# A change to a kernel

A Trainium2 kernel in Tile. Each change is traced through the code before it is run; then its result is given, and at the end why.

## The inputs

From the reference program:

~~~python
D_MODEL = 1024
BATCH = 1
SEQ = 256
DEPTH = 2
GRID_W = 64
CTX_LEN = 256
ATT_HEADS = 8
ATT_HEAD_DIM = 64
ATT_QK_DIM = ATT_HEADS * 2 * ATT_HEAD_DIM
ATT_V_DIM = ATT_HEADS * 2 * ATT_HEAD_DIM
Q_BLOCK = 128
ROPE_BASE = 10000.0
ROPE_PAIRS = ATT_HEAD_DIM // 4
SSD_D_INNER = 2 * D_MODEL
SSD_HEAD_DIM = 64
SSD_HEADS = SSD_D_INNER // SSD_HEAD_DIM
SSD_GROUPS = 8
SSD_STATE = 128
SSD_CONV = 5
SSD_CHUNK = 128
SSD_CONV_DIM = SSD_D_INNER + 2 * SSD_GROUPS * SSD_STATE
D_FF = 4 * D_MODEL
N_BRANCH = 2
N_MOD = 6
IN_DIM = 2 * ATT_QK_DIM + ATT_V_DIM + SSD_D_INNER + SSD_CONV_DIM + 2 * SSD_HEADS + N_BRANCH * D_MODEL
kernel_name = 'hybrid_diffattn_ssd_dit_trunk'
~~~

The reference program's inputs, by name, type and shape:

~~~text
x: float32 [1, 256, 1024]
c: float32 [1, 1024]
ctx: float32 [1, 256, 1024]
c_ctx: float32 [1024]
ada_w: float32 [2, 1024, 6144]
ada_b: float32 [2, 6144]
norm_mix_g: float32 [2, 1024]
w_in: float32 [2, 1024, 11328]
conv_w: float32 [2, 5, 4096]
conv_b: float32 [2, 4096]
dt_bias_f: float32 [2, 32]
dt_bias_b: float32 [2, 32]
a_log_f: float32 [2, 32]
a_log_b: float32 [2, 32]
ssd_d: float32 [2, 32]
ssd_norm_g: float32 [2, 2048]
lambda_q1: float32 [2, 64]
lambda_k1: float32 [2, 64]
lambda_q2: float32 [2, 64]
lambda_k2: float32 [2, 64]
attn_subln_g: float32 [2, 128]
w_attn_o: float32 [2, 1024, 1024]
w_ssd_o: float32 [2, 2048, 1024]
w_out: float32 [2, 1024, 1024]
norm_mlp_g: float32 [2, 1024]
w_mlp1: float32 [2, 1024, 4096]
w_mlp2: float32 [2, 4096, 1024]
final_norm_g: float32 [1024]
~~~

## The kernel

This version passes the check below. Parts that the changes do not touch are left out, as marked.

~~~python
import math
from contextlib import ExitStack, nullcontext
import numpy as np
import concourse.bass as bass
import concourse.tile as tile
from concourse import mybir
from concourse._compat import with_exitstack
F32 = mybir.dt.float32
F32R = mybir.dt.float32r
BF16 = mybir.dt.bfloat16
I32 = mybir.dt.int32
AF = mybir.ActivationFunctionType
ALU = mybir.AluOpType
AX = mybir.AxisListType
PSUM = bass.MemoryType.PSUM
DRAM = bass.MemoryType.DRAM
P = 128
D = 1024
KD = D // P
SEQ = 256
TOK = 512
NT = 4
DEPTH = 2
G = 8
HPG = 4
HD = 64
KF = 4
NV = 8 + 8 + 16 + 160 + 32 + 16 + 1 + 48
VB = 288
EARLY = (0, 1, 2, 8, "c", "x", 3, "x", 5, 9, 6, -1, 10, -2, 11, -3, 7, 4, -4, 12, -5, 13, -6, 14, -7, 15, -8)
POOLF = ((6, 0), (6, 1), (7, 0), (7, 1))
HDVE = ((6, 1), (7, 0), (7, 1))
LATER = (((6, 0), (9, 1), (10, 0), (10, 1), (-5, 0), (-5, 1)), ((6, 1), (11, 0), (11, 1), (4, 0)), ((7, 0), (4, 1), (12, 0), (-6, 0), (12, 1)),
         ((7, 1), (13, 0), (-7, 0), (13, 1), (-6, 1)), ((14, 0), (14, 1)), ((15, 0), (15, 1), (-7, 1)), (), ())
@with_exitstack
def trunk(ctx, tc, x_in, c_in, c_col, ada_w, wt, wb, pv, rows, consts, fin_g, out):
    nc = tc.nc
    V, A, PE, GP = nc.vector, nc.scalar, nc.tensor, nc.gpsimd
    pool = lambda name, bufs=1, **kw: ctx.enter_context(tc.tile_pool(name=name, bufs=bufs, **kw))
    cp = pool("cp")
    wp = pool("wp")
    hp = pool("hp")
    sp = pool("sp")
    dp = pool("dp", space=DRAM)
    pp = pool("pp", bufs=3, space=PSUM)
    pm = pool("pm", bufs=5, space=PSUM)
    onecol = cp.tile([P, 1], F32, name="onecol")
    V.memset(onecol, 1.0)
    cact_d = dp.tile([P, 2, D], F32, name="cact_d")
    modcs = []
    for l in range(DEPTH):
        modcs.append(cp.tile([P, 48, 2], F32, name=f"modc{l}"))
    def S_tile(i, n=TOK):
        return sp.tile([P, n], F32, tag=f"S{i}", name=f"S{i}")
    def raw_tile(src, n):
        raw = wp.tile([P, n], F32, tag="raw", name="raw", bufs=3)
        nc.sync.dma_start(raw, src)
        return raw
    def load_w(src, n=D, split=False):
        raw = raw_tile(src, n)
        hi = wp.tile([P, n], F32R, tag="whi", name="whi", bufs=3)
        A.copy(hi, raw)
        lo = wp.tile([P, n], F32R, tag="wlo", name="wlo", bufs=3)
        m = n // 2 if split else n
        GP.tensor_sub(lo[:, :m], raw[:, :m], hi[:, :m].bitcast(F32))
        if split:
            V.tensor_sub(lo[:, m:], raw[:, m:], hi[:, m:].bitcast(F32))
        return hi, lo
    def mm3(ps, w, xs, cols, first=True, last=True):
        hi, lo = w
        c = slice(*cols)
        nk = len(xs)
        for k, (xh, xl) in enumerate(xs):
            ks = slice(k * P, (k + 1) * P)
            PE.matmul(ps[:, c], lhsT=hi[:, ks], rhs=xh[:, c], start=first and k == 0, stop=False)
            PE.matmul(ps[:, c], lhsT=hi[:, ks], rhs=xl[:, c], start=False, stop=False)
            end = PE.matmul(ps[:, c], lhsT=lo[:, ks], rhs=xh[:, c], start=False, stop=last and k == nk - 1)
        return end
    def rsqrt_small(pl, y, x, shp):
        t = pl.tile(shp, F32, tag="nwt", name="nwt", bufs=2)
        V.tensor_scalar(t.bitcast(I32), x.bitcast(I32), 1, None, op0=ALU.logical_shift_right)
        V.tensor_scalar(y.bitcast(I32), t.bitcast(I32), -1.0, float(0x5F3759DF), op0=ALU.mult, op1=ALU.add)
        V.tensor_scalar(x, x, -0.5, None, op0=ALU.mult)
        for _ in range(3):
            V.tensor_mul(t, y, y)
            V.tensor_mul(t, t, x)
            V.scalar_tensor_tensor(out=y, in0=t, scalar=1.5, in1=y, op0=ALU.add, op1=ALU.mult)
    last_y = [None]
    def traced(engine):
        return next(i for i in reversed(nc.cur_bb.bb.instructions) if i.engine == engine)
    def behind(ins):
        return tc.issue_after(ins.ins) if ins is not None else nullcontext()
    def rstd_cols(pl, parts, T, scale, eps, table=False, mid=None, pin=None):
        nt = T // P
        pss = []
        for t in range(nt):
            pss.append(pm.tile([P, 1], F32, tag="m", name="ps_ss"))
        with behind(pin):
            for i, a in enumerate(parts):
                for t in range(nt):
                    PE.matmul(pss[t], lhsT=a[:, t * P:(t + 1) * P], rhs=onecol, start=i == 0, stop=i == len(parts) - 1)
        if mid:
            mid()
        m = pl.tile([P, nt], F32, tag="nm", name="nm", bufs=2)
        y = pl.tile([P, nt], F32, tag="ny", name="ny", bufs=2)
        for t in range(nt):
            V.tensor_scalar(m[:, t:t + 1], pss[t], scale, eps, op0=ALU.mult, op1=ALU.add)
        if table:
            r = pl.tile([P, nt], F32, tag="nr", name="nr", bufs=2)
            A.activation(r, m, AF.Sqrt)
            V.tensor_scalar(m, m, -0.5, None, op0=ALU.mult)
            V.reciprocal(y, r)
            V.tensor_mul(r, y, y)
            V.tensor_mul(r, r, m)
            last_y[0] = V.scalar_tensor_tensor(out=y, in0=r, scalar=1.5, in1=y, op0=ALU.add, op1=ALU.mult)
        else:
            rsqrt_small(pl, y, m, [P, nt])
        return y
    def rstd_rows(y, T, pin=None):
        pb = pm.tile([P, T], F32, tag="m", name="ps_bc")
        with behind(pin):
            for t in range(T // P):
                PE.matmul(pb[:, t * P:(t + 1) * P], lhsT=y[:, t:t + 1].to_broadcast([P, P]), rhs=ident,
                          start=True, stop=True)
        return pb
    def rstd_bc(pl, parts, T, scale, eps, table=False, mid=None):
        return rstd_rows(rstd_cols(pl, parts, T, scale, eps, table, mid), T)
    def sumsq(accs, src, T, f):
        if f == 0:
            A.activation(accs, src, AF.Square)
            return [accs]
        sq = t1.tile([P, T], F32, tag="ht", name="sq", bufs=3)
        A.activation(sq, src, AF.Square)
        if f == KD - 1:
            return [accs, sq]
        V.tensor_add(accs, accs, sq)
        return [accs]
    def ada(pl, ca, l, tiles, streams, split=(), load=None):
        for f in tiles:
            raw = (load or raw_tile)(ada_w[l, f], D)
            for s in streams:
                jt = "jka" if f in split else "jkv"
                junk = pl.tile([P, D], BF16, tag=jt, name=jt)
                if f in split:
                    pr = pl.tile([P, D], F32, tag="prod", name="prod", bufs=3)
                    GP.tensor_mul(pr, raw, ca[:, s, :])
                    A.activation(junk, pr, AF.Copy, scale=0.5, accum_out=modcs[l][:, f, s:s + 1])
                else:
                    V.tensor_tensor_reduce(out=junk, in0=raw, in1=ca[:, s, :], scale=0.5, scalar=0.0,
                                           op0=ALU.mult, op1=ALU.add, accum_out=modcs[l][:, f, s:s + 1])
    def ada_bias(l, f0, f1, ns):
        V.tensor_tensor(modcs[l][:, f0:f1, 0:ns], modcs[l][:, f0:f1, 0:ns],
                        pvs[l][:, 241 + f0:241 + f1].unsqueeze(2).to_broadcast([P, f1 - f0, ns]), op=ALU.add)
    def h_tiles():
        hs = []
        for k in range(KD):
            hi = hp.tile([P, TOK], F32R, tag=f"hh{k}", name=f"hh{k}")
            lo = hp.tile([P, TOK], F32R, tag=f"hl{k}", name=f"hl{k}")
            hs.append((hi, lo))
        return hs
    def norm_h(hs, xs, rb, sc, bi, s, k, dve=False):
        a, b = s * SEQ, s * SEQ + SEQ
        hi, lo = hs[k]
        t = t1.tile([P, SEQ], F32, tag="ht", name="ht", bufs=3)
        V.scalar_tensor_tensor(out=t, in0=xs[k][:, a:b], scalar=sc, in1=rb, op0=ALU.mult, op1=ALU.mult)
        if dve:
            A.activation(hi[:, a:b], t, AF.Identity, bias=bi)
            V.scalar_tensor_tensor(out=lo[:, a:b], in0=t, scalar=bi, in1=hi[:, a:b].bitcast(F32), op0=ALU.add, op1=ALU.subtract)
        else:
            A.activation(t, t, AF.Identity, bias=bi)
            A.copy(hi[:, a:b], t)
            GP.tensor_sub(lo[:, a:b], t, hi[:, a:b].bitcast(F32))
    def make_h(pl, hs, xs, rb, aff, bof, s, k):
        norm_h(hs, xs, rb, aff[:, k, s:s + 1], bof[:, k, s:s + 1], s, k)
    def affine(l, f0, g0, ns):
        a = npool.tile([P, KD, 2], F32, tag=f"aff{f0}{l}", name=f"aff{f0}{l}")
        V.scalar_tensor_tensor(out=a[:, :, 0:ns], in0=modcs[l][:, f0:f0 + 8, 0:ns], scalar=1.0,
                               in1=pvs[l][:, g0:g0 + 8].unsqueeze(2).to_broadcast([P, KD, ns]), op0=ALU.add, op1=ALU.mult)
        return a
    npool = ctx.enter_context(tc.tile_pool(name="np", bufs=1))
    cst = cp.tile([P, 8 * P + 544], F32, name="cst")
# ... lines 182 to 187 left out
    for l in range(DEPTH):
        pvs.append(cp.tile([P, NV], F32, name=f"pv{l}"))
    fing = cp.tile([P, KD], F32, name="fing")
    def load_consts():
        nc.sync.dma_start(cst[:, P:], consts[:, P:])
        nc.sync.dma_start(pvs[1], pv[1])
        nc.sync.dma_start(fing, fin_g)
    def v_mm(psv, toks, k, hi, lo, r, n):
        xh, xl = hs[k]
        for t in toks:
            ts_ = slice(t * P, (t + 1) * P)
            ps = psv[t]
            PE.matmul(ps[:, :n], lhsT=xh[:, ts_], rhs=hi[:, r], start=k == 0, stop=False)
            PE.matmul(ps[:, :n], lhsT=xl[:, ts_], rhs=hi[:, r], start=False, stop=False)
            end = PE.matmul(ps[:, :n], lhsT=xh[:, ts_], rhs=lo[:, r], start=False, stop=k == KD - 1)
        return end
    def v_ps(t):
        return pm.tile([P, TOK], F32, tag="m", name="ps_v")
    t1 = ctx.enter_context(tc.tile_pool(name="t1", bufs=1))
    first = len(nc.cur_bb.bb.instructions)
    with tc.tile_pool(name="t0", bufs=1) as t0:
        cact = t0.tile([P, 2, D], F32, name="cact")
        orow = t0.tile([1, P], F32, name="orow")
        V.memset(orow, 1.0)
        crs = []
        for s in range(2):
            cr = t0.tile([1, D], F32, name=f"cr{s}")
            nc.sync.dma_start(cr, c_in[s:s + 1, :])
            crs.append(cr)
        ccol = t0.tile([P, KD, 2], F32, name="ccol")
        nc.sync.dma_start(ccol, c_col)
        aws, wvs = {}, {}
        def early(f):
            aws[f] = t0.tile([P, D], F32, tag="eraw", name="eraw", bufs=10)
            nc.sync.dma_start(aws[f], ada_w[0, f])
        def early_w(k):
            wvs[k] = t0.tile([P, 512], F32, tag="wraw", name="wraw", bufs=6)
            nc.sync.dma_start(wvs[k], wb[0, :, k * 512:(k + 1) * 512])
        xs = []
        for i in EARLY:
            if i == "x":
                for k in range(len(xs), len(xs) + 4):
                    t = S_tile(k)
                    nc.sync.dma_start(t, x_in[:, k, :])
                    xs.append(t)
            elif i == "c":
                nc.sync.dma_start(ident, consts[:, 0:P])
# ... lines 235 to 239 left out
        ro = t0.tile([1, P], F32R, name="ro")
        A.copy(ro, orow)
        cth = t0.tile([P, KD, 2], F32, name="cth")
        warm = t0.tile([P, 1], F32, name="warm")
        pcs = []
        for s in range(2):
            for h in range(2):
                hs_ = slice(h * 512, h * 512 + 512)
                ch = t0.tile([1, 512], F32R, tag="ch", name="ch", bufs=2)
                A.copy(ch, crs[s][:, hs_])
                cl = t0.tile([1, 512], F32R, tag="cl", name="cl", bufs=2)
                V.tensor_sub(cl, crs[s][:, hs_], ch.bitcast(F32))
                pc = pm.tile([P, 512], F32, tag="m", name="ps_c")
# ... lines 253 to 259 left out
        def cact_bc(i):
            s, hs_, pc = pcs[i]
            ct = t0.tile([P, 512], F32, tag="ct", name="ct", bufs=2)
            A.activation(ct, pc, AF.Tanh, scale=0.5)
            V.scalar_tensor_tensor(out=cact[:, s, hs_], in0=ct, scalar=1.0, in1=pc, op0=ALU.add, op1=ALU.mult)
        am, prods = {}, {}
        def am_tile(f):
            if f not in am:
                am[f] = t0.tile([P, 2], F32, name=f"am{f}")
            return am[f]
        def ttr(f, s):
            junk = t0.tile([P, D], BF16, tag="jkv", name="jkv")
            V.tensor_tensor_reduce(out=junk, in0=aws[f], in1=cact[:, s, :], scale=0.5, scalar=0.0,
                                   op0=ALU.mult, op1=ALU.add, accum_out=am_tile(f)[:, s:s + 1])
        def prod(f, s):
            prods[f, s] = t0.tile([P, D], F32, tag="prod", name="prod", bufs=3)
            GP.tensor_mul(prods[f, s], aws[f], cact[:, s, :])
        def pacc(f, s):
            junk = t0.tile([P, D], BF16, tag="jka", name="jka")
            A.activation(junk, prods[f, s], AF.Copy, scale=0.5, accum_out=am_tile(f)[:, s:s + 1])
        def fix(f):
            m = am[f]
            if f < KD:
                V.tensor_scalar(m, m, ab0[:, f:f + 1], None, op0=ALU.add)
            else:
                V.tensor_scalar(m, m, ng0[:, f - KD:f - KD + 1], gb[:, f - KD:f - KD + 1], op0=ALU.mult, op1=ALU.add)
        pa = pp.tile([2, 512], F32, tag="pp", name="ps_ad")
        def shifts(q0, q1):
            for q in range(q0, q1):
                PE.matmul(pa, lhsT=ccol[:, q, :], rhs=aws[q // 2][:, (q % 2) * 512:(q % 2) * 512 + 512],
                          start=q == 0, stop=q == KD - 1)
        acc = t0.tile([P, TOK], F32, name="acc0")
        def square(k):
            if k == 0:
                A.activation(acc, xs[0], AF.Square)
            else:
                sq = t0.tile([P, TOK], F32, tag="sq", name="sq", bufs=3)
                A.activation(sq, xs[k], AF.Square)
                V.tensor_add(acc, acc, sq)
# ... lines 299 to 311 left out
        gb = t0.tile([P, KD], F32, name="gb")
        V.scalar_tensor_tensor(out=gb, in0=ab0[:, 8:16], scalar=1.0, in1=ng0, op0=ALU.add, op1=ALU.mult)
# ... lines 314 to 316 left out
        sh = t0.tile([2, 512], F32, name="sh")
        A.copy(sh, pa)
        pt = pp.tile([P, 4, 2], F32, tag="pp", name="ps_at")
        def shift_cols():
            for f in range(4):
                PE.transpose(pt[:, f, :], sh[:, f * P:(f + 1) * P], ident[0:2, 0:2])
        rb = rstd_bc(t0, [acc], TOK, 1.0 / D, 1e-6, table=True, mid=shift_cols)
        am03 = t0.tile([P, 4, 2], F32, name="am03")
        V.tensor_tensor(am03, pt, ab0[:, 0:4].unsqueeze(2).to_broadcast([P, 4, 2]), op=ALU.add)
        for f in range(4):
            am[f] = am03[:, f, :]
        rbs2 = [rb[:, 0:SEQ], rb[:, SEQ:TOK]]
        ttr(9, 0)
        hs = h_tiles()
        v0 = [v_ps(t) for t in range(NT)]
        for k in range(KD):
            hi = wp.tile([P, 512], F32R, tag="whi", name="whi", bufs=3)
            A.copy(hi, wvs[k])
            lo = wp.tile([P, 512], F32R, tag="wlo", name="wlo", bufs=3)
            GP.tensor_sub(lo, wvs[k], hi.bitcast(F32))
            for s in range(2):
                norm_h(hs, xs, rbs2[s], am[8 + k][:, s:s + 1], am[k][:, s:s + 1], s, k, dve=(k, s) in HDVE)
            v_mm(v0, range(NT), k, hi, lo, slice(0, 512), 512)
            for f, s in LATER[k]:
                if f < 0:
                    pacc(-f, s)
                elif (f, s) in POOLF:
                    prod(f, s)
                else:
                    ttr(f, s)
                if s == 1 and (f < 0 or (f, s) not in POOLF):
                    fix(abs(f))
        startup = nc.cur_bb.bb.instructions[first:]
        load_consts()
        nc.sync.dma_start(cact_d, cact)
    prev = {}
    for i in startup:
        if i.engine in prev:
            tc.add_manual_dep(i, prev[i.engine], mybir.DependencyInfo(mybir.DependencyClass.NoSync, mybir.DependencyReason.DATA),
# ... lines 356 to 359 left out
    for l in range(DEPTH):
        full = l < DEPTH - 1
        T = TOK if full else SEQ
        ntq = T // P
        chunks = (2, 3, 0, 1) if full else (0, 1)
        lam_init = 0.8 - 0.6 * math.exp(-0.3 * l)
        widx = [0]
        def next_w(split=False):
            i = widx[0]
            widx[0] += 1
            return load_w(wt[l, i], split=split)
        lay = ExitStack()
        lp = lay.enter_context(tc.tile_pool(name=f"lp{l}", bufs=1))
        pvl = pvs[l]
        nmg, nlg, sng = pvl[:, 0:8], pvl[:, 8:16], pvl[:, 16:32]
        cw, cb, dch, subg = pvl[:, 32:192], pvl[:, 192:224], pvl[:, 224:240], pvl[:, 240:241]
        modc = modcs[l]
        if l:
            x_spill = []
            for k in range(KD):
                d = dp.tile([P, T], F32, tag=f"xd{k}", name=f"xd{k}")
                nc.sync.dma_start(d, xs[k][:, :T])
                x_spill.append(d)
        ph = ExitStack()
        wk = ph.enter_context(tc.tile_pool(name=f"wk{l}", bufs=1))
        def tmp(tag="th", bufs=2, n=TOK):
            return wk.tile([P, n], F32, tag=tag, name=tag, bufs=bufs)
        after = ExitStack()
        if l == 0:
            for i in tails.values():
                if i.engine != nc.sync.engine:
                    after.enter_context(tc.issue_after(i))
        rowt = tmp("es", 4)[:, 0:384]
        nc.sync.dma_start(rowt, rows[l])
        lamp = tmp("es", 4)[:, 0:128].rearrange("p (a c) -> p a c", a=2)
        rl = rowt[:, 128:384].rearrange("p (a b c) -> p a b c", a=2, b=2)
        V.tensor_mul(lamp, rl[:, :, 0, :], rl[:, :, 1, :])
        lams = wk.tile([P, 2], F32, name="lams")
        V.tensor_reduce(lams, lamp, axis=AX.X, op=ALU.add)
        A.activation(lams, lams, AF.Exp)
        neglam = wk.tile([P, 1], F32, name="neglam")
        V.scalar_tensor_tensor(out=neglam, in0=lams[:, 1:2], scalar=-lam_init, in1=lams[:, 0:1],
                               op0=ALU.add, op1=ALU.subtract)
        subs = wk.tile([P, 1], F32, name="subs")
# ... lines 404 to 406 left out
        def vtile(t, half):
            vt[t][half] = S_tile(2 * t + half)
            return vt[t][half]
        def v_half0(toks_, after=None):
            v0 = {t: v_ps(t) for t in toks_}
            for k in range(0, KD, 2):
                hi, lo = load_w(wb[l, :, k * 512:(k + 2) * 512], split=True)
                for i in range(2):
                    end = v_mm(v0, toks_, k + i, hi, lo, slice(i * 512, i * 512 + 512), 512)
                if after:
                    after(k // 2, end)
            for t in toks_:
                A.copy(vtile(t, 0), v0[t])
        if l == 0:
            for t in range(NT):
                A.copy(vtile(t, 0), v0[t])
        else:
            n = norms[1]
            v_half0((0, 1), lambda f, end: n.cols(end) if f == 0 else n.rows(end) if f == 1 else n.make(range(4 * f - 8, 4 * f - 4)))
            v_half0((2, 3))
        for j in range(2):
            psv = {t: (pm if t % 2 else pp).tile([P, TOK], F32, tag="m" if t % 2 else "pp", name="ps_v") for t in range(NT)}
            for a, b in ((0, 3), (3, 6), (6, 8)):
                o = KD * 512 + j * KD * VB + a * VB
                hi, lo = load_w(wb[l, :, o:o + (b - a) * VB], n=(b - a) * VB, split=True)
                for k in range(a, b):
                    v_mm(psv, range(NT), k, hi, lo, slice((k - a) * VB, (k - a + 1) * VB), VB)
            for t in range(NT):
                ps = psv[t]
                if j == 0:
                    V.tensor_add(u[:, t, :], ps[:, 0:64], rowt[:, 0:64])
                    A.copy(vtile(t, 1)[:, 0:VB - 64], ps[:, 64:VB])
                else:
                    A.copy(vt[t][1][:, VB - 64:512], ps[:, :VB])
        after.close()
        def t256(tag, bufs):
            return tmp(tag, bufs)[:, :NT * 64].rearrange("p (t h) -> p t h", t=NT)
# ... lines 444 to 446 left out
        V.scalar_tensor_tensor(out=e, in0=u, scalar=-1.0, in1=u, op0=ALU.mult, op1=ALU.max)
        A.activation(e, e, AF.Exp, scale=-1.0)
        V.tensor_scalar(s2, e, 2.0, None, op0=ALU.add)
# ... lines 450 to 456 left out
        V.tensor_scalar(u, u, 0.0, None, op0=ALU.max)
        V.tensor_scalar(e, e, 2.0, None, op0=ALU.mult)
        V.tensor_mul(dt, dt, e)
        V.tensor_add(dt, dt, u)
        ea = wk.tile([P, 64], F32, name="ea")
# ... lines 462 to 465 left out
        ecs = wk.tile([P, NT, 64], F32, name="ecs")
        wst = wk.tile([P, NT, 64], F32, name="wst")
        cdec = wk.tile([P, NT, 64], F32, name="cdec")
        for dst, mf, mb in ((ecs, Um, Lm), (wst, SLm, SUm), (cdec, ones, ones)):
            ps = pm.tile([P, NT, 64], F32, tag="m", name="ps_cs")
# ... lines 471 to 474 left out
        for d in range(2):
            ps = pm.tile([P, NT, P], F32, tag="m", name="ps_ct")
# ... lines 477 to 481 left out
            csr = wk.tile([P, NT, P], F32R, name=f"csr{d}")
# ... lines 483 to 485 left out
            lt = wk.tile([P, NT, P], F32R, name=f"lt{d}")
# ... lines 487 to 495 left out
        V.tensor_scalar(ecs, ecs, 0.5, None, op0=ALU.mult)
        dt4 = wk.tile([P, NT, 64], F32, name="dt4")
        V.tensor_scalar(dt4, dt, 0.25, None, op0=ALU.mult)
        dch5 = wk.tile([P, 16], F32, name="dch5")
        V.tensor_scalar(dch5, dch, 0.5, None, op0=ALU.mult)
        sng5 = lp.tile([P, 16], F32, name="sng5")
        V.tensor_scalar(sng5, sng, 0.5, None, op0=ALU.mult)
        ssacc = npool.tile([P, TOK], F32, tag="acc", name="ssacc")[:, :T]
        yz_d, att_d = [], []
        def proj(n, split=False, name="ps_p"):
            w = next_w(split)
            ps = pp.tile([P, TOK], F32, tag="pp", name=name)
            mm3(ps, w, hs, (0, n))
            return ps
        def conv_silu(ps, wi, n, tag, bufs):
            ns = n // SEQ
            a = wk.tile([P, TOK], F32, tag=tag, name=tag, bufs=bufs)
# ... lines 513 to 525 left out
        def mixer(g, x2, b2, c2, qts):
            half, hc = g // 4, (g % 4) * P
            s0a = wk.tile([P, 4], F32, tag="s0a", name="s0a", bufs=2)
            ssa = wk.tile([P, 4], F32, tag="ssa", name="ssa", bufs=2)
            osb = wk.tile([P, 4, P], F32, tag="osb", name="osb", bufs=1)
# ... lines 531 to 533 left out
            def span(t):
                return (0, TOK) if t < 2 else (SEQ, SEQ)
            def scores(t):
                koff, nk = span(t)
                es = []
                mx = wk.tile([P, 4], F32, tag="mx", name="mx", bufs=4)
                for c in range(2):
                    ps = pm.tile([P, TOK], F32, tag="m", name="ps_sc")
# ... lines 542 to 558 left out
            def atr(t):
                koff, nk = span(t)
                pt = pm.tile([P, TOK], F32, tag="m", name="ps_at")
                for kt in range(nk // P):
                    PE.transpose(pt[:, kt * P:(kt + 1) * P], ets[t][:, kt * P:(kt + 1) * P], ident)
                aT = tmp("aT", 2)
                A.copy(aT[:, :nk], pt[:, :nk])
                ats[t] = aT
            def pvm(t):
                koff, nk = span(t)
                po = pm.tile([P, P], F32, tag="m", name="ps_o")
                for kt in range(nk // P):
                    PE.matmul(po, lhsT=ats[t][:, kt * P:(kt + 1) * P], rhs=vt[kt + koff // P][half][:, hc:hc + P],
                              start=kt == 0, stop=kt == nk // P - 1)
                A.activation(osb[:, t, :], po, AF.Square, accum_out=ssa[:, t:t + 1])
                A.copy(osb[:, t, :], po)
            def onorm():
                n = slice(0, ntq)
                y = wk.tile([P, 4], F32, tag="ya", name="ya", bufs=2)
                V.scalar_tensor_tensor(out=s0a[:, n], in0=s0a[:, n], scalar=1e-6, in1=s0a[:, n], op0=ALU.mult, op1=ALU.mult)
                V.scalar_tensor_tensor(out=s0a[:, n], in0=ssa[:, n], scalar=1.0 / P, in1=s0a[:, n], op0=ALU.mult, op1=ALU.add)
                rsqrt_small(wk, y[:, n], s0a[:, n], [P, ntq])
                for t in tq:
                    A.activation(osb[:, t, :], osb[:, t, :], AF.Copy, scale=y[:, t:t + 1])
            def oT():
                pt = pm.tile([P, TOK], F32, tag="m", name="ps_oT")
                for t in tq:
                    PE.transpose(pt[:, t * P:(t + 1) * P], osb[:, t, :], ident)
                if g % 2 == 0:
                    att_d.append(dp.tile([P, 2, T], F32, tag=f"att{g // 2}", name=f"att{g // 2}"))
                ao = tmp("yz", 1)
                A.activation(ao[:, :T], pt[:, :T], AF.Copy, scale=subs)
                nc.sync.dma_start(att_d[g // 2][:, g % 2, :], ao[:, :T])
            xtok = wk.tile([P, NT, 2 * P], F32, tag="xtok", name="xtok")
            btok = wk.tile([P, NT, P], F32, tag="btok", name="btok")
# ... lines 594 to 596 left out
            ysb = wk.tile([P, ntq, HPG, HD], F32, tag="ysb", name="ysb")
            y1 = wk.tile([P, 2, T], F32, tag="y1", name="y1")
            def toks():
                for i in range(2):
                    pt = pm.tile([P, NT, P], F32, tag="m", name="ps_xt")
                    for t in range(NT):
                        PE.transpose(pt[:, t, :], x2[i][:, t * P:(t + 1) * P], ident)
                    A.mul(xtok[:, :, i * P:(i + 1) * P], pt, 0.5)
                pt = pm.tile([P, NT, P], F32, tag="m", name="ps_bt")
                for t in range(NT):
                    PE.transpose(pt[:, t, :], b2[:, t * P:(t + 1) * P], ident)
                A.mul(btok, pt, 0.5)
            def xdec(t, d):
                xd = wk.tile([P, HPG, HD], F32, tag="xd", name="xd", bufs=2)
                V.tensor_tensor(xd, xtok[:, t, :].rearrange("p (h e) -> p h e", h=HPG),
                                wst[:, t, hf if d == 0 else hb].unsqueeze(2).to_broadcast([P, HPG, HD]), op=ALU.mult)
                xds[t, d] = xd
            def state(t, d, nxt):
                ps = pm.tile([P, HPG, HD], F32, tag="m", name="ps_st")
                PE.matmul(ps, lhsT=btok[:, t, :], rhs=xds[t, d], start=True, stop=True)
                hh = hf if d == 0 else hb
                if nxt not in Hs:
                    Hs[nxt] = wk.tile([P, 2, HPG, HD] if nxt < 2 else [P, HPG, HD], F32, tag=f"H{nxt}", name=f"H{nxt}")
                H = Hv(nxt, d)
                if t == (2, 3)[d]:
                    A.copy(H, ps)
                else:
                    V.tensor_tensor(H, Hv(t, d), cdec[:, t, hh].unsqueeze(2).to_broadcast([P, HPG, HD]), op=ALU.mult)
                    V.tensor_add(H, H, ps)
            def Hv(t, d):
                return Hs[t][:, d] if t < 2 else Hs[t]
            def rbuild(t):
                for d in range(2):
                    R = wk.tile([P, HPG, P], F32R, tag="R", name="R", bufs=4)
                    for h in range(HPG):
                        GP.tensor_scalar(R[:, h, :], csrs[d][:, t, :].bitcast(F32), ind[:, 4 * g + h:4 * g + h + 1], 1.0,
                                         op0=ALU.mult, op1=ALU.mult)
                    Rs.setdefault(t, []).append(R)
            def cbm(t):
                tk = slice(t * P, (t + 1) * P)
                pcb = pm.tile([P, P], F32, tag="m", name="ps_cb")
                PE.matmul(pcb, lhsT=b2[:, tk], rhs=c2[:, tk], start=True, stop=True)
                cbu = wk.tile([P, P], F32, tag="cbu", name="cbu", bufs=2)
                V.tensor_mul(cbu, pcb, Um)
                cbl = wk.tile([P, P], F32, tag="cbl", name="cbl", bufs=2)
                V.tensor_mul(cbl, pcb, Lm)
                M = wk.tile([P, HPG, P], F32, tag="M", name="M", bufs=2)
# ... lines 644 to 648 left out
            def seg(t):
                E = wk.tile([P, HPG, P], F32, tag="E", name="E", bufs=1)
                pss = []
                for d in range(2):
                    pse = pm.tile([P, HPG, P], F32, tag="m", name="ps_sg")
                    PE.matmul(pse, lhsT=lts[d][:, t, :], rhs=Rs[t][d], start=True, stop=True)
                    pss.append(pse)
                A.copy(E, pss[0])
                V.tensor_tensor(E, E, pss[1], op=ALU.min)
                A.activation(E, E, AF.Exp)
                V.tensor_mul(Ms[t], Ms[t], E)
            def ych(t):
                tk = slice(t * P, (t + 1) * P)
                M = Ms[t]
                py = pm.tile([P, 2, P], F32, tag="m", name="ps_y")
# ... lines 664 to 668 left out
                pz = pm.tile([P, 2, HPG, HD], F32, tag="m", name="ps_z")
# ... lines 670 to 682 left out
            def yout():
                yd = dp.tile([P, 2, T], F32, tag=f"yz{g}", name=f"yz{g}")
                for i in range(2):
                    pt = pm.tile([P, TOK], F32, tag="m", name="ps_yT")
# ... lines 687 to 727 left out
        def step():
            for gen in list(live):
                if next(gen, 0) == 0:
                    live.remove(gen)
        def rope(raw, qk):
# ... lines 733 to 738 left out
            q0 = wk.tile([P, 2, TOK], F32R, tag="q0", name="q0")
            q1 = wk.tile([P, 2, TOK], F32R, tag="q1", name="q1")
            kl = wk.tile([P, TOK], F32R, tag="kl", name="kl")
# ... lines 742 to 750 left out
        def zproj(g):
            z2s[g] = []
            for i in range(2):
                step()
                ps = proj(T)
                t = tmp()
                A.activation(t[:, :T], ps[:, :T], AF.Tanh, scale=0.5)
                z = wk.tile([P, T], F32, tag=f"z2{i}", name=f"z2{i}")
                V.scalar_tensor_tensor(out=z, in0=t[:, :T], scalar=1.0, in1=ps[:, :T], op0=ALU.add, op1=ALU.mult)
                z2s[g].append(z)
        for g in range(G):
# ... lines 762 to 770 left out
            qk = wk.tile([P, 2, TOK], F32, tag="qk", name="qk", bufs=1)
            for i in range(2):
                step()
                n = T if i == 0 else TOK
                ps = proj(n)
                A.copy(raw[:, i, :], ps[:, 0:SEQ])
                if n > SEQ:
                    A.copy(qk[:, i, SEQ:], ps[:, SEQ:])
            qts = rope(raw, qk)
            if g:
# ... lines 781 to 784 left out
        for f in range(KD):
            step()
            ps = proj(T, not full)
            t = S_tile(f, T)
            A.activation(t, ps[:, :T], AF.Tanh, scale=0.5)
            m1.append(t)
        while live:
# ... lines 792 to 794 left out
        hpool = late.enter_context(tc.tile_pool(name=f"hpool{l}", bufs=1))
        todo = []
        if full:
            lt_pool = late.enter_context(tc.tile_pool(name="late", bufs=1))
            cact = lt_pool.tile([P, 2, D], F32, name="cact2")
            nc.sync.dma_start(cact, cact_d)
            todo = [(0, f, (0, 1)) for f in range(16, 48)] + [(1, f, (0, 1)) for f in range(16)]
            todo += [(1, f, (0,)) for f in range(16, 48)]
        def late_raw(src, n):
            raw = lt_pool.tile([P, n], F32, tag="araw", name="araw", bufs=2)
            nc.sync.dma_start(raw, src)
            return raw
        def more_ada(n=1):
            for _ in range(min(n, len(todo))):
                al, f, st = todo.pop(0)
                with tc.issue_after(traced(V.engine)):
                    ada(lt_pool, cact, al, (f,), st, load=late_raw)
        gp = ExitStack()
        gpool = gp.enter_context(tc.tile_pool(name=f"gp{l}", bufs=2))
        yp = gp.enter_context(tc.tile_pool(name=f"yp{l}", bufs=1))
        def pair_split(r, dst, scale):
            for i in range(2):
                rv = r[:, i * T:(i + 1) * T]
                if scale is not None:
                    V.tensor_scalar(rv, rv, scale[:, i:i + 1], None, op0=ALU.mult)
                hi, lo = dst(i)
                A.copy(hi, rv)
                (V if i == 0 else GP).tensor_sub(lo, rv, hi.bitcast(F32))
                yield hi, lo
        def big(tag, k):
            hi = yp.tile([P, T], F32R, tag=f"{tag}h{k}", name=f"{tag}h{k}")
            lo = yp.tile([P, T], F32R, tag=f"{tag}l{k}", name=f"{tag}l{k}")
            return hi, lo
        def yz_load(j):
            r = raw_tile(yz_d[j].rearrange("p a t -> p (a t)"), 2 * T)
            return pair_split(r, lambda i: big("B" if j < 4 else "A", (2 * j + i) % 8), sng5[:, 2 * j:2 * j + 2])
        tgs, att, yzs = [], [], []
        for f in range(KD):
            ps = proj(T, not full)
            t = yp.tile([P, T], F32, name=f"gs{f}")
            A.activation(t, ps[:, :T], AF.Tanh, scale=0.5)
            tgs.append(t)
            if f % 2:
                j = f // 2
                r = raw_tile(att_d[j].rearrange("p a t -> p (a t)"), 2 * T)
                att += pair_split(r, lambda i: big('A', 2 * j + i), None)
            more_ada()
        ycol = rstd_cols(lp, [ssacc], T, 0.25 / 2048.0, 1e-6)
        for f in range(KD):
            w = next_w(not full)
            pa = pp.tile([P, TOK], F32, tag="pp", name="ps_ao")
            end = mm3(pa, w, att, (0, T))
            V.scalar_tensor_tensor(out=m1[f], in0=m1[f], scalar=1.0, in1=pa[:, :T], op0=ALU.add, op1=ALU.mult)
            if f < 4:
                yzs += yz_load(f)
            more_ada()
            if f == 4:
                rbs = rstd_rows(ycol, T, pin=end)
                for i in range(KD):
                    V.scalar_tensor_tensor(out=tgs[i], in0=tgs[i], scalar=1.0, in1=rbs, op0=ALU.add, op1=ALU.mult)
        mg = []
        for q in range(2):
            for f in range(KD):
                pa = pp.tile([P, TOK], F32, tag="pp", name="ps_so")
                mm3(pa, next_w(not full), yzs[8 * q:8 * q + 8], (0, T))
                t = gpool.tile([P, T], F32, tag="gt", name="gt")
                V.tensor_mul(t, tgs[f], pa[:, :T])
                if q == 0:
                    more_ada()
                    GP.tensor_add(m1[f], m1[f], t)
                    if f < 4:
                        yzs += yz_load(4 + f)
                else:
                    V.tensor_add(t, t, m1[f])
                    hi, lo = big("B", f)
                    A.copy(hi, t)
                    V.tensor_sub(lo, t, hi.bitcast(F32))
                    mg.append((hi, lo))
        if full:
            ada_bias(0, 16, 40, 2)
        segs = [(0, 0, SEQ)] + ([(1, SEQ, TOK)] if full else [])
        ns = len(segs)
        mod2h = lp.tile([P, KD, ns], F32, name="mod2h")
        V.tensor_scalar(mod2h, modc[:, 16:24, 0:ns], 0.5, None, op0=ALU.mult)
        aff2 = affine(l, 32, 8, ns)
        ml = ExitStack()
        xs = []
        for f in range(KD):
            xt = S_tile(f, T)
            nc.sync.dma_start(xt, x_spill[f])
            xs.append(xt)
        hs = h_tiles()
        w0 = widx[0]
        def resid(racc, s, gate, xs_in, tag, after=None):
            a, b = s * SEQ, s * SEQ + SEQ
            acc = racc[:, a:b]
            parts = None
            for f in range(KD):
                w = next_w(True)
                ps = pp.tile([P, TOK], F32, tag="pp", name=tag)
                end = mm3(ps, w, xs_in, (a, b))
                if after:
                    after(f, end)
                V.scalar_tensor_tensor(out=xs[f][:, a:b], in0=ps[:, a:b], scalar=gate[:, f, s:s + 1], in1=xs[f][:, a:b],
                                       op0=ALU.mult, op1=ALU.add)
                parts = sumsq(acc, xs[f][:, a:b], SEQ, f)
            return parts
        class Norm:
            def __init__(self, parts, s, aff, bof):
                self.parts, self.s, self.aff, self.bof = parts, s, aff, bof
            def cols(self, end=None):
                self.y = rstd_cols(t1, self.parts, SEQ, 1.0 / D, 1e-6, table=True, pin=end)
            def rows(self, end=None):
                self.rb = rstd_rows(self.y, SEQ, pin=end)
            def make(self, ks):
                for k in ks:
                    make_h(t1, hs, xs, self.rb, self.aff, self.bof, self.s, k)
            def hidden(self, f, end):
                if f == 0:
                    self.cols(end)
                elif f == 1:
                    self.rows(end)
                else:
                    self.make(((0, 1), (2,), (3,), (4,), (5,), (6, 7))[f - 2])
        norms = []
        racc = npool.tile([P, TOK], F32, tag="acc", name="racc")[:, :T]
        for s in range(ns):
            widx[0] = w0
            norms.append(Norm(resid(racc, s, mod2h, mg, "ps_out", norms[0].hidden if s else None), s, aff2, modc[:, 24:32, :]))
        if not full:
            norms[0].cols()
            norms[0].rows()
            norms[0].make(range(KD))
        gp.close()
        mp = ml.enter_context(tc.tile_pool(name=f"mp{l}", bufs=1))
        for q in range(KF):
            rs = []
            pss = {}
            nsplit = 4 if q == 0 and full else 0
            w0 = widx[0]
            for j in range(nsplit):
                pss[j] = (pp if j < 3 else pm).tile([P, TOK], F32, tag="pp" if j < 3 else "m", name="ps_h")
                end = mm3(pss[j], next_w(True), hs, (0, SEQ))
                if j == 0:
                    norms[1].cols(end)
                elif j == 1:
                    norms[1].rows(end)
                else:
                    norms[1].make(range(4 * j - 8, 4 * j - 4))
            widx[0] = w0
            for j in range(8):
                if j < nsplit:
                    ps = pss[j]
                    mm3(ps, next_w(True), hs, (SEQ, TOK))
                else:
                    ps = proj(T, not full)
                r = mp.tile([P, T], F32, tag="r", name="r", bufs=3)
                V.tensor_scalar(r, ps[:, :T], 0.0, None, op0=ALU.max)
                V.tensor_mul(r, r, ps[:, :T])
                hi = mp.tile([P, TOK], F32R, tag=f"rh{j}", name=f"rh{j}", bufs=2)
                lo = mp.tile([P, TOK], F32R, tag=f"rl{j}", name=f"rl{j}", bufs=2)
                A.copy(hi[:, :T], r)
                V.tensor_sub(lo[:, :T], r, hi[:, :T].bitcast(F32))
                rs.append((hi, lo))
                if q == 0 and j >= 4:
                    more_ada(2)
                elif j < 7:
                    more_ada()
            if full and q == 0:
                ada_bias(0, 40, 48, 2)
            if q < KF - 1:
                for f in range(KD):
                    w = next_w(not full)
                    ps = pp.tile([P, TOK], F32, tag="pp", name="ps_m2")
                    mm3(ps, w, rs, (0, T))
                    for s, a, b in segs:
                        V.scalar_tensor_tensor(out=xs[f][:, a:b], in0=ps[:, a:b], scalar=modc[:, 40 + f, s:s + 1],
                                               in1=xs[f][:, a:b], op0=ALU.mult, op1=ALU.add)
                    more_ada()
            else:
                if full:
                    ada_bias(1, 0, 16, 2)
                    ada_bias(1, 16, 48, 1)
                    aff1 = affine(1, 8, 0, 2)
                    hs = h_tiles()
                w0 = widx[0]
                norms = []
                racc = npool.tile([P, TOK], F32, tag="acc", name="racc")[:, :T]
                for s in range(ns):
                    widx[0] = w0
                    n = Norm(resid(racc, s, modc[:, 40:48, :], rs, "ps_m2", norms[0].hidden if s else None), s,
                             aff1 if full else None, modcs[1][:, 0:8, :])
                    norms.append(n)
        if not full:
            norms[0].cols()
            norms[0].rows()
            for f in range(KD):
                V.scalar_tensor_tensor(out=xs[f], in0=xs[f], scalar=fing[:, f:f + 1], in1=norms[0].rb, op0=ALU.mult, op1=ALU.mult)
                nc.sync.dma_start(out[:, f, :], xs[f])
        ml.close()
        late.close()
        lay.close()
def _tiles(w):
    kt, n = w.shape[0] // P, w.shape[1] // P
    return w.reshape(kt, P, n, P).transpose(2, 1, 0, 3)
def _layout(inp):
    f = lambda a: np.ascontiguousarray(np.asarray(a))
    inp = {k: np.asarray(v) for k, v in inp.items()}
    cols = lambda a: a.reshape(-1, P).T
    arr = {}
    xc = np.concatenate([inp["x"][0], inp["ctx"][0]], 0)
# ... lines 1006 to 1012 left out
    for l in range(DEPTH):
# ... lines 1014 to 1039 left out
        pvs.append(np.concatenate([
            cols(inp["norm_mix_g"][l]), cols(inp["norm_mlp_g"][l]), cols(inp["ssd_norm_g"][l]), cw,
            cols(inp["conv_b"][l]), cols(np.repeat(inp["ssd_d"][l], HD)), cols(inp["attn_subln_g"][l]),
            cols(inp["ada_b"][l])], 1))
        rw = np.concatenate([inp["dt_bias_f"][l], inp["dt_bias_b"][l], inp["a_log_f"][l], inp["a_log_b"][l],
                             inp["lambda_q1"][l], inp["lambda_k1"][l], inp["lambda_q2"][l], inp["lambda_k2"][l]])
# ... lines 1046 to 1049 left out
    masks = [r == cidx, r <= cidx, r >= cidx, r > cidx, r < cidx, r >= 0 * cidx]
    tok = np.arange(SEQ)
    inv = np.float32(10000.0) ** (-np.arange(16, dtype=np.float32) / 16)
    ang = np.concatenate([(tok // 64).astype(np.float32)[:, None] * inv, (tok % 64).astype(np.float32)[:, None] * inv], 1)
    cs, sn = np.cos(ang).T, np.sin(ang).T
    arr["consts"] = f(np.concatenate([m.astype(np.float32) for m in masks]
                                     + [np.tile(cs, (4, 1)), np.concatenate([-sn, sn, -sn, sn], 0), np.tile(np.eye(32), (4, 1))]
# ... lines 1057 to 1059 left out
_ORDER = ["x_in", "c_in", "c_col", "ada_w", "wt", "wb", "pv", "rows", "consts", "fin_g"]
def kernel(**inputs):
    import concourse.bacc as bacc
    from concourse.bass_utils import run_bass_kernel_spmd
    arr = _layout(inputs)
    nc = bacc.Bacc("TRN2", target_bir_lowering=False, num_devices=1)
    args = [nc.dram_tensor(n, arr[n].shape, mybir.dt.from_np(arr[n].dtype), kind="ExternalInput").ap() for n in _ORDER]
    out = nc.dram_tensor("out", (P, KD, SEQ), F32, kind="ExternalOutput").ap()
    with tile.TileContext(nc) as tc:
        trunk(tc, *args, out)
    r = run_bass_kernel_spmd(nc, [arr], core_ids=[0])
    o = r.results[0]["out"]
    return np.ascontiguousarray(o.transpose(1, 0, 2).reshape(D, SEQ).T)[None]
~~~

## The check

Each version is built for the chip and then run in the instruction-level simulator with its race detector on. The run must end, and the outputs must be finite and agree with the reference within bounds. A version can fail by a data race, a semaphore race, a deadlock, NaN or inf, wrong values, a read of memory that it has not written, or a refusal by the build. The simulator fills memory that was never written with NaN and refuses most reads of bytes that still belong to an earlier tile. Tile gives a tile its slot at its first write; tiles of one tag take their slots in the order in which the code first writes them, while other ready work may be reordered; a deadlock over slots is found when the kernel is built. The race detector takes semaphore waits and drains, with what follows from them, as order. Queue order serves between TensorE's matmuls and transposes, except in the row-tile case below; on another engine it does not order a compute instruction's write after an earlier compute instruction's read, whatever the distance. It also counts as data races, when nothing orders them, two engines on one PSUM bank and 32-partition quadrant, reads included; two matmuls from different row tiles of one tiling mode into one bank and quadrant; and two Pool instructions in which different Q7 cores both read or both write the same 16 partitions, the cores being counted from each operand's start partition. A wait on an engine's compute instruction covers its earlier compute instructions. Most reads of SBUF or PSUM bytes last written under another tensor's name are refused, padding included.

## Change 1, to the kernel above

~~~diff
--- before.py
+++ after.py
@@ -170,8 +170,8 @@
             A.activation(t, t, AF.Identity, bias=bi)
             A.copy(hi[:, a:b], t)
             GP.tensor_sub(lo[:, a:b], t, hi[:, a:b].bitcast(F32))
-    def make_h(pl, hs, xs, rb, aff, bof, s, k):
-        norm_h(hs, xs, rb, aff[:, k, s:s + 1], bof[:, k, s:s + 1], s, k)
+    def make_h(pl, hs, xs, rb, aff, bof, s, k, dve=False):
+        norm_h(hs, xs, rb, aff[:, k, s:s + 1], bof[:, k, s:s + 1], s, k, dve)
     def affine(l, f0, g0, ns):
         a = npool.tile([P, KD, 2], F32, tag=f"aff{f0}{l}", name=f"aff{f0}{l}")
         V.scalar_tensor_tensor(out=a[:, :, 0:ns], in0=modcs[l][:, f0:f0 + 8, 0:ns], scalar=1.0,
@@ -825,8 +825,14 @@
             hi = yp.tile([P, T], F32R, tag=f"{tag}h{k}", name=f"{tag}h{k}")
             lo = yp.tile([P, T], F32R, tag=f"{tag}l{k}", name=f"{tag}l{k}")
             return hi, lo
+        def spilled(src):
+            if full:
+                return raw_tile(src, 2 * T)
+            r = yp.tile([P, 2 * T], F32, tag="yraw", name="yraw", bufs=3)
+            nc.sync.dma_start(r, src)
+            return r
         def yz_load(j):
-            r = raw_tile(yz_d[j].rearrange("p a t -> p (a t)"), 2 * T)
+            r = spilled(yz_d[j].rearrange("p a t -> p (a t)"))
             return pair_split(r, lambda i: big("B" if j < 4 else "A", (2 * j + i) % 8), sng5[:, 2 * j:2 * j + 2])
         tgs, att, yzs = [], [], []
         for f in range(KD):
@@ -836,7 +842,7 @@
             tgs.append(t)
             if f % 2:
                 j = f // 2
-                r = raw_tile(att_d[j].rearrange("p a t -> p (a t)"), 2 * T)
+                r = spilled(att_d[j].rearrange("p a t -> p (a t)"))
                 att += pair_split(r, lambda i: big('A', 2 * j + i), None)
             more_ada()
         ycol = rstd_cols(lp, [ssacc], T, 0.25 / 2048.0, 1e-6)
@@ -859,7 +865,7 @@
                 mm3(pa, next_w(not full), yzs[8 * q:8 * q + 8], (0, T))
                 t = gpool.tile([P, T], F32, tag="gt", name="gt")
                 V.tensor_mul(t, tgs[f], pa[:, :T])
-                if q == 0:
+                if q == 0 or (f < 3):
                     more_ada()
                     GP.tensor_add(m1[f], m1[f], t)
                     if f < 4:
@@ -906,9 +912,9 @@
                 self.y = rstd_cols(t1, self.parts, SEQ, 1.0 / D, 1e-6, table=True, pin=end)
             def rows(self, end=None):
                 self.rb = rstd_rows(self.y, SEQ, pin=end)
-            def make(self, ks):
+            def make(self, ks, dve=False):
                 for k in ks:
-                    make_h(t1, hs, xs, self.rb, self.aff, self.bof, self.s, k)
+                    make_h(t1, hs, xs, self.rb, self.aff, self.bof, self.s, k, dve and k % 2)
             def hidden(self, f, end):
                 if f == 0:
                     self.cols(end)
@@ -924,7 +930,7 @@
         if not full:
             norms[0].cols()
             norms[0].rows()
-            norms[0].make(range(KD))
+            norms[0].make(range(KD), True)
         gp.close()
         mp = ml.enter_context(tc.tile_pool(name=f"mp{l}", bufs=1))
         for q in range(KF):
@@ -940,7 +946,7 @@
                 elif j == 1:
                     norms[1].rows(end)
                 else:
-                    norms[1].make(range(4 * j - 8, 4 * j - 4))
+                    norms[1].make(range(4 * j - 8, 4 * j - 4), True)
             widx[0] = w0
             for j in range(8):
                 if j < nsplit:
@@ -956,9 +962,7 @@
                 A.copy(hi[:, :T], r)
                 V.tensor_sub(lo[:, :T], r, hi[:, :T].bitcast(F32))
                 rs.append((hi, lo))
-                if q == 0 and j >= 4:
-                    more_ada(2)
-                elif j < 7:
+                if 3 <= j < 6 if q == 0 else j < 7:
                     more_ada()
             if full and q == 0:
                 ada_bias(0, 40, 48, 2)
@@ -978,19 +982,32 @@
                     aff1 = affine(1, 8, 0, 2)
                     hs = h_tiles()
                 w0 = widx[0]
+                xgs = {}
+                def scaled(f, end):
+                    if f:
+                        xgs[f - 1] = xg = mp.tile([P, T], F32, name=f"xg{f - 1}")
+                        A.activation(xg, xs[f - 1], AF.Copy, scale=fing[:, f - 1:f])
                 norms = []
                 racc = npool.tile([P, TOK], F32, tag="acc", name="racc")[:, :T]
                 for s in range(ns):
                     widx[0] = w0
-                    n = Norm(resid(racc, s, modc[:, 40:48, :], rs, "ps_m2", norms[0].hidden if s else None), s,
+                    hook = norms[0].hidden if s else None if full else scaled
+                    n = Norm(resid(racc, s, modc[:, 40:48, :], rs, "ps_m2", hook), s,
                              aff1 if full else None, modcs[1][:, 0:8, :])
                     norms.append(n)
         if not full:
             norms[0].cols()
             norms[0].rows()
-            for f in range(KD):
-                V.scalar_tensor_tensor(out=xs[f], in0=xs[f], scalar=fing[:, f:f + 1], in1=norms[0].rb, op0=ALU.mult, op1=ALU.mult)
-                nc.sync.dma_start(out[:, f, :], xs[f])
+            rb = mp.tile([P, T], F32, name="rbf")
+            A.copy(rb, norms[0].rb)
+            for f in (7, 0, 3, 1, 2, 5, 4, 6):
+                if f == 7:
+                    V.scalar_tensor_tensor(out=xs[f], in0=xs[f], scalar=fing[:, f:f + 1], in1=norms[0].rb, op0=ALU.mult, op1=ALU.mult)
+                elif f in (0, 2):
+                    GP.tensor_mul(xgs[f], xgs[f], rb)
+                else:
+                    V.tensor_mul(xgs[f], xgs[f], norms[0].rb)
+                nc.sync.dma_start(out[:, f, :], xgs.get(f, xs[f]))
         ml.close()
         late.close()
         lay.close()
~~~

### Trace

1. Hunks in order.
- `make_h`, `Norm.make`: a `dve` flag reaches `norm_h`; True is passed in layer 1's `norms[0].make(range(KD), True)` and in layer 0's q = 0 hidden loop, where odd k take the DVE branch.
- `spilled`: in layer 1 the reloads of `att_d` and `yz_d` use `yp` tag "yraw", bufs=3, [128, 512]; layer 0 still uses "raw" (bufs=3).
- The `ps_so` loop: `if q == 0 or (f < 3)` sends q = 1, f = 0, 1, 2 into the first branch.
- The MLP loop: in q = 0, `more_ada()` runs at j = 3, 4, 5 only.
- Layer 1's tail: `scaled` writes `xg0`..`xg6` on ACT; `rbf` copies `norms[0].rb` to SBUF; the products are split between V and GP.

2. DVE branch of `norm_h`: `A.activation(hi, t, Identity, bias=bi)` writes the F32R half, then V computes `lo = (t + bi) - hi`. All of `t`, `bi` and `hi` are in SBUF and written first; startup uses the same form through HDVE. `dve and k % 2` gives False, 0 or 1, all valid as a condition. Nothing fails here.

3. `spilled` in layer 1: T = 256, so `r` is [128, 512] fp32, 2 KiB, three slots = 6 KiB. `yp` tiles in layer 1 have half layer 0's width: 32 A/B tiles and 8 `gs` tiles of 1 KiB each rather than 2 KiB, so 40 KiB is freed against 6 KiB added. Space closes.

4. The `ps_so` loop, unchanged trips q = 0: f = 0 runs mm3 on `yzs[0:8]` (tags Bh0..Bl7), then `yz_load(4)` writes `big("A", 0)` and `big("A", 1)`. f = 1, 2, 3 write A2..A7. The earlier A tiles are `att`, last read by the `ps_ao` loop, already finished in code order. After this `yzs` holds 16 pairs, 8..15 being these A tiles.

5. New trips q = 1, f = 0: `mm3(pa, next_w(...), yzs[8:16], (0, T))` reads A0..A7. Then the first branch runs, `f < 4` holds, and `yz_load(4)` runs again: `big("A", 0)` makes a new tile of tag Ah0, whose first write is `A.copy(hi, rv)`. `yp` has bufs=1, so that write needs the old Ah0 released. Are there later readers of the old Ah0? The slice `yzs[8:16]` is unaffected by the append (it still names the original tiles), so f = 1..7 of q = 1 all read old Ah0. The release comes only after the f = 7 matmuls. The copy must wait for matmuls that stand later in the code.

6. Can the scheduler simply run the later work first? Other ready work may pass the blocked copy, so the question is whether f = 7 is reachable. In layer 0 the tag "raw" has three slots, and both weights (`load_w`) and `spilled` take them, in code order: W0, r4, W1, r5, W2, r6, W3, and so on.
- r4 is read by `A.copy(hi, rv)` into new Ah0: blocked, so r4's slot stays held.
- W1 loads, is split into whi/wlo and freed; r5 takes a slot, and its copy to new Ah2 is blocked in the same way.
- W2 passes through the third slot and frees it; r6 takes it, and its copy to Ah4 is blocked.
Now r4, r5 and r6 hold all three slots. W3's `nc.sync.dma_start(raw, src)` needs one.

7. Does anything release r4? Its accessors are the DMA, the `tensor_scalar`, the A.copy and the subtraction. The copy needs old Ah0, whose last reader is f = 7. That matmul needs W7, which follows W3 in tag order. W3 needs r4, r5 or r6 freed. The cycle is W3 → r4 → Ah0 → f = 7 matmul → W7 → W3. Reordering cannot help: tag order puts W3 after r6. The V, ACT and GP work of f = 0..2 is not part of any way out.

8. Values, had it run: q = 1 with f < 3 never reaches `mg.append`, so `mg` has five pairs, from f = 3..7. `resid` would run mm3 over k = 0..4, multiplying weight blocks 0..4 by channels 3..7: wrong residuals.

9. The `todo` count in layer 0: 8 (gates) + 8 (`ps_ao`) + 8 + 3 (`ps_so`) = 27. `ada_bias(0, 16, 40, 2)` needs 24: satisfied. The q = 0 hidden loop adds 3, giving 30, but `ada_bias(0, 40, 48, 2)` needs 32. Columns 46 and 47 of `modc0` would be read before `accum_out` writes them: a read of unwritten memory. By the end: 30 + 8 + 15 + 15 + 7 = 75 of 80, so `ada_bias(1, 16, 48, 1)` also meets unwritten columns. These faults appear only when the simulator runs.

10. Tail: `scaled` is called as `after(f, end)` before xs[f] is updated, and reads xs[f-1], already final; `xg0`..`xg6` are written and f = 7 uses `xs[7]`. `rbf` is written by ACT from PSUM, so both GP products read only SBUF. V takes one PSUM tensor input, `norms[0].rb`. The Trainium skill's PSUM page allows that and forbids GpSimd there, and no GP operand is PSUM. The tail holds.

11. Ranking: the slot cycle of steps 5 to 7 is forced on every schedule and would be met when the kernel is scheduled, before simulation. The unwritten modulation columns and the short `mg` stand behind it. Forecast: the build will find a deadlock over the "raw" and A slots in layer 0.

Verdict before the run: it deadlocks (chance of passing: 2 in 100).

### Result

The version deadlocked.

~~~text
DeadlockException: Deadlock detected!
Tile S3_8722 (needed by I-8723, InstDMACopy from kernel.py::890) is waiting for a slot of tag 'S3' (without tag= or offset=, a tile's tag is its name) of pool 'sp' (bufs=1); all of that tag's slots are held by S3_6995.
Tile S4_8724 (needed by I-8725, InstDMACopy from kernel.py::890) is waiting for a slot of tag 'S4' (without tag= or offset=, a tile's tag is its name) of pool 'sp' (bufs=1); all of that tag's slots are held by S4_7064.
Tile S5_8726 (needed by I-8727, InstDMACopy from kernel.py::890) is waiting for a slot of tag 'S5' (without tag= or offset=, a tile's tag is its name) of pool 'sp' (bufs=1); all of that tag's slots are held by S5_7119.
Tile S6_8728 (needed by I-8729, InstDMACopy from kernel.py::890) is waiting for a slot of tag 'S6' (without tag= or offset=, a tile's tag is its name) of pool 'sp' (bufs=1); all of that tag's slots are held by S6_7172.
Tile S7_8730 (needed by I-8731, InstDMACopy from kernel.py::890) is waiting for a slot of tag 'S7' (without tag= or offset=, a tile's tag is its name) of pool 'sp' (bufs=1); all of that tag's slots are held by S7_7213.
Tile Ah0_8408 (needed by I-8410, InstTensorCopy from kernel.py::821) is waiting for a slot of tag 'Ah0' (without tag= or offset=, a tile's tag is its name) of pool 'yp0' (bufs=1); all of that tag's slots are held by Ah0_8040.
Tile Ah1_8413 (needed by I-8415, InstTensorCopy from kernel.py::821) is waiting for a slot of tag 'Ah1' (without tag= or offset=, a tile's tag is its name) of pool 'yp0' (bufs=1); all of that tag's slots are held by Ah1_8045.
Tile Ah2_8460 (needed by I-8462, InstTensorCopy from kernel.py::821) is waiting for a slot of tag 'Ah2' (without tag= or offset=, a tile's tag is its name) of pool 'yp0' (bufs=1); all of that tag's slots are held by Ah2_8092.
[cut]
~~~

## Trying a fix

Steps 5 to 7: `Ah0_8408` waits on `Ah0_8040`, and `S3_8722` to `S7_8730` wait on `m1[3]` to `m1[7]`, unread past the stall; the message is cut. Only `more_ada()` belongs under `f < 3`. Step 9's shortage is mended too: q = 0 must supply at least eight calls.

~~~diff
--- before.py
+++ after.py
@@ -866,6 +866,7 @@
                 t = gpool.tile([P, T], F32, tag="gt", name="gt")
                 V.tensor_mul(t, tgs[f], pa[:, :T])
-                if q == 0 or (f < 3):
+                if q == 0 or f < 3:
                     more_ada()
+                if q == 0:
                     GP.tensor_add(m1[f], m1[f], t)
                     if f < 4:
@@ -964,5 +965,5 @@
                 rs.append((hi, lo))
                 if 3 <= j < 6 if q == 0 else j < 7:
-                    more_ada()
+                    more_ada(3 if q == 0 else 1)
             if full and q == 0:
                 ada_bias(0, 40, 48, 2)
~~~

With q = 1 no longer reloading, the A tiles keep their readers and `mg` gets eight pairs. The `todo` count becomes 27 before the MLP, 36 after its q = 0 hidden loop (32 needed), then 36 + 8 + 15 + 15 + 7 = 81 against 80 entries. Three calls in one trip pass through two "araw" slots, each freed by a ready V instruction. The remaining risk is an ordering in layer 1's tail, which the deadlock hid. Chance of passing: 90 in 100.

The patched version passed the check.

The pass confirms that the deadlock is gone and that no fault hidden behind it failed the check; it was not run on a chip. The patch cures the fault. It gives up part of the thinned `more_ada` schedule: three trips now make three calls each, nine in all, against twelve before the change. No run tested the second hunk alone, so the need for it rests on the counts.

## Why change 1 failed

The rule that decides the case is Tile's, and the check applies it when the kernel is built: a slot of a `bufs=1` tag passes on only after the old tile's last reader, and a tag's tiles are first written in code order. Before the change only q = 0 reloaded, when the old A tiles were `att`, whose readers all stand earlier. The printed part of the message shows no waiter on "raw", so that link is derived from the code.

On a chip. The build stops while the instructions are being ordered, so no program exists and nothing reaches a chip.

The trace in hindsight. Steps 5 to 7 decided it, by the true cause. The printed part of the message leaves the "raw" link of step 6 unconfirmed, though `S3` to `S7` being stuck agrees with f = 0 to 2 running and f = 3 not.

Recounted for the failing version: `mg` has 5 pairs; the calls are 27, then 30 against 32 needed, then 75 of 80. Neither of these second faults was run. In the patched version `mg` gets all 8 pairs, and the calls are 24 + 3 = 27, then 36, then 81, enough for the 80 entries.

To carry over. When a condition is widened so that a later pass enters a branch, check everything in that branch, not just the call being moved: a reload that needs an old tile's slot must not precede readers of that tile that themselves need slots the reload holds.
